# A change to a kernel

A Trainium2 kernel in raw Bass. Each change is traced through the code before it is run; then its result is given, and at the end why.

## The inputs

From the reference program:

~~~python
D_MODEL = 1024
BATCH = 1
SEQ = 512
DEPTH = 1
CHUNK = 64
EPS = 1e-6
A_HEADS = 8
A_KV_HEADS = 2
A_HEAD_DIM = 64
A_GROUP = A_HEADS // A_KV_HEADS
A_WINDOW = 128
A_WINDOW_CHUNKS = A_WINDOW // CHUNK
REL_BUCKETS = 32
REL_MAX_DIST = 128
B_HEADS = 4
B_KEY_DIM = 128
B_VAL_DIM = 128
B_CONV = 4
B_CONV_CH = 2 * B_HEADS * B_KEY_DIM + B_HEADS * B_VAL_DIM
MEM_LEN = 256
X_HEADS = 4
X_HEAD_DIM = 128
N_GROUPS = 4
EXPERTS_PER_GROUP = 8
N_EXPERTS = N_GROUPS * EXPERTS_PER_GROUP
TOP_K_IN_GROUP = 2
D_EXPERT = 256
IN_SIZES = (A_HEADS * A_HEAD_DIM, A_KV_HEADS * A_HEAD_DIM, A_KV_HEADS * A_HEAD_DIM,
            B_HEADS * B_KEY_DIM, B_HEADS * B_KEY_DIM, B_HEADS * B_VAL_DIM, B_HEADS * B_VAL_DIM,
            B_HEADS, B_HEADS, D_MODEL, D_MODEL)
IN_COLS = sum(IN_SIZES)
kernel_name = "hybrid_swa_gdn_hmoe_block"
~~~

The reference program's inputs, by name, type and shape:

~~~text
x: float32 [1, 512, 1024]
mem: float32 [1, 256, 1024]
rel_bias_table: float32 [32, 8]
norm_mix_g: float32 [1, 1024]
w_in: float32 [1, 1024, 4872]
a_sink: float32 [1, 8]
b_conv_w: float32 [1, 4, 1536]
b_A_log: float32 [1, 4]
b_dt_bias: float32 [1, 4]
b_norm_g: float32 [1, 128]
w_up_a: float32 [1, 512, 1024]
w_up_b: float32 [1, 512, 1024]
w_out: float32 [1, 1024, 1024]
norm_x_g: float32 [1, 1024]
norm_mem_g: float32 [1, 1024]
w_cq: float32 [1, 1024, 512]
w_ck: float32 [1, 1024, 512]
w_cv: float32 [1, 1024, 512]
w_co: float32 [1, 512, 1024]
norm_ffn_g: float32 [1, 1024]
w_group_router: float32 [1, 1024, 4]
b_group_router: float32 [1, 4]
w_expert_router: float32 [1, 1024, 32]
b_expert_router: float32 [1, 32]
w_exp_gate: float32 [1, 32, 1024, 256]
w_exp_up: float32 [1, 32, 1024, 256]
w_exp_down: float32 [1, 32, 256, 1024]
norm_final_g: float32 [1024]
~~~

## The kernel

This version passes the check below. Parts that the changes do not touch are left out, as marked.

~~~python
import itertools
from contextlib import ExitStack
import numpy as np
import concourse.bass as bass
from concourse import mybir
F32 = mybir.dt.float32
F32R = mybir.dt.float32r
I32 = mybir.dt.int32
ALU = mybir.AluOpType
ACT = mybir.ActivationFunctionType
AX = mybir.AxisListType.X
P = 128
# ... lines 13 to 20 left out
B_HEADS = 4
# ... lines 22 to 90 left out
def pieces_after(job):
    k = job[0]
    if k in ("kk", "tv") and job[1] % 2:
# ... lines 94 to 97 left out
def job_order():
# ... lines 99 to 109 left out
    jobs += [("ak",), ("av",)] + [("aq", j) for j in range(4)]
    def chunk_pair(a, b):
        out = []
        for kind in ("G", "kk", "tA", "qk", "tk", "tAT", "tv"):
# ... lines 114 to 119 left out
        for c in (a, b):
            out += [("u", c)] + [("o1", c)] * (c > 0) + [("S", c)] * (c < NT - 1) + [("o2", c)]
        return out
    delta = chunk_pair(0, 1) + chunk_pair(2, 3)
    pieces = [("gp", f, kk) if kk < KD - 1 else ("ga", f) for f in range(8) for kk in range(KD)]
    for job in delta:
# ... lines 126 to 131 left out
    pt = [[("pt", t, g) for g in range(4 if t else 2)] for t in range(NT)]
    jobs += sc[0] + [("gb", 0)] + sc[1] + [("gb", 1), ("gb", 2)] + pt[0] + sc[2] + [("gb", 3), ("pv", 0)]
    jobs += pt[1] + sc[3] + [("gb", 4)] + [("ty", c) for c in range(NT)] + [("pv", 1)] + pt[2] + [("gb", 5), ("pv", 2), ("gb", 6), ("gb", 7)]
    jobs += pt[3] + [("hT", "mem", t, q) for t in range(NM) for q in range(2)] + [("pv", 3)]
# ... lines 136 to 142 left out
    jobs += [("ck", 0, 0), turn[1][3], ("ck", 0, 1), ("ck", 1, 0), ("cq", 0), ("cq", 1), ("ck", 1, 1)] + [("xs", t, 0) for t in range(NT)]
    jobs += [("cq", 2), ("xp", 0, 0), ("xp", 1, 0), ("cq", 3), ("xw", 0), ("xw", 1)]
    jobs += [("xs", 0, 1), ("xs", 1, 1), ("xp", 2, 0), ("xp", 3, 0), ("xs", 2, 1), ("xw", 2), ("xw", 3), ("xp", 0, 1), ("xp", 1, 1), ("xv", 0)]
    jobs += [("xs", 3, 1), ("xp", 2, 1), ("xv", 1), ("co", 0, 0), ("xv", 2), ("co", 1, 0), ("xp", 3, 1), ("co", 0, 1), ("xv", 3)]
    turn = [[("hT", "ffn", t, q) for q in range(2)] for t in range(NT)]
    jobs += [turn[0][0], ("co", 1, 1), turn[0][1], turn[1][0], ("co", 2, 0), turn[1][1], ("rt", 0), ("co", 2, 1), ("rt", 1), ("pos", 0)]
    jobs += turn[2] + [("co", 3, 0), ("pos", 1), ("rt", 2), ("hT", "ffn", 3, 0), ("co", 3, 1), ("ra", 3), ("kr", 0), ("hT", "ffn", 3, 1), ("pos", 2), ("kr", 1), ("rt", 3)]
    jobs += [("g0", 0), ("g0", 1), ("pos", 3), ("g0", 2), ("g0", 3), ("ls",), ("gt",), ("most",)]
    return jobs
PARTIAL = ("gp", "wp", "g0", "ra", "xw")
# ... lines 153 to 159 stand in the diff
def split(job):
    return job[0] in ("conv", "z", "ak", "aq", "gp", "ga", "gb", "ua", "ub", "wp", "wo", "cq", "co")
def low_in_place(c):
    return c[0] in ("ua", "ub") or c == ("wo", 0) or (c[0] == "w_in" and (c[1] < C_BQ or c[1] >= C_GA))
def emptied_by(job):
    if job == ("g0", NT - 1):
        return "act"
    if job[0] in PARTIAL or job[0] == "kr":
        return None
    if job in COPIED_BY_DVE:
        return "dve"
    return "act" if job[0] in ON_ACT or job[:2] == ("hT", "ffn") else "dve"
def chunks_of(job):
# ... lines 173 to 177 left out
    if k == "aq":
        return [("w_in", C_AQ + 128 * (job[1] // 2))]
    if k in ("ak", "av"):
        return [("w_in", C_AK)]
    if k in ("gp", "ga"):
        return [("w_in", C_GA + 256 * (job[1] // 2))]
    if k == "gb":
# ... lines 185 to 193 left out
    if k == "cq":
        return [("cq", 256 * (job[1] // 2))]
# ... lines 196 to 198 left out
def program(nc, x, mem, rel_bias_table, norm_mix_g, w_in, a_sink, b_conv_w, b_A_log, b_dt_bias, b_norm_g,
# ... lines 200 to 206 left out
        for n, job in enumerate(j for j in jobs if emptied_by(j) == who):
            nth[job] = n + 1
    xmax_count, xsum_count, count = {}, {}, 0
    sums_after = {("xs", t, 0): [("xs", t - 1, 0)] * (t > 0) + [("xs", t, 0)] * (t == NT - 1) for t in range(NT)}
    sums_after |= {("xp", 2, 0): [("xs", 0, 1)], ("xs", 2, 1): [("xs", 1, 1), ("xs", 2, 1)], ("xs", 3, 1): [("xs", 3, 1)]}
    for job in jobs:
        if job[0] == "xs":
# ... lines 214 to 217 left out
    for job in jobs:
# ... lines 219 to 224 left out
    for job in jobs:
# ... lines 226 to 230 left out
    said = {("w_in", C_GB + 256): ("o2", NT - 1), ("ub", 0): ("cv", 0), ("cq", 0): ("wo", 1, 3), ("co", 512): ("xs", 3, 1)}
    for n in range(2, 7):
        said["w_in", C_BQ + 256 * n if n < 6 else C_BZ + 256] = ("conv", 2 * n - 3)
    for n, job in enumerate((("kk", 0), ("PX", 0, 1), ("kk", 2), ("PX", 2, 1))):
# ... lines 235 to 238 left out
    low_at = {("gb", 3) if job == ("gb", 2) else job: m for job, m in split_at.items()}
# ... lines 240 to 242 left out
    for n, job in enumerate(jobs):
        gates, routes = at["G", 0] <= n <= at["ga", 7], n >= at["ra", LAST_TILE]
        if job[0] in ("gp", "ga"):
# ... lines 246 to 252 left out
        elif job[0] in LATE_BANKS:
# ... lines 254 to 257 left out
        if job[0] in ("wp", "xw", "ra"):
            unfinished.add(bank_index[job])
        elif job[0] in ("wo", "xv") or job == ("rt", LAST_TILE):
# ... lines 261 to 267 left out
    with ExitStack() as ctx:
        def sb(name, shape, dt=F32):
            return ctx.enter_context(nc.sbuf_tensor(name, shape, dt))
        def sem(name):
            return ctx.enter_context(nc.semaphore(name))
        bank = ctx.enter_context(nc.psum_tensor("bank", [P, BANKS, 512], F32))
        xres = sb("xres", [P, NT, D])
# ... lines 275 to 306 left out
        zs = cut(NT * T, "p (i h d) -> p i h d", i=NT, h=B_HEADS)
# ... lines 308 to 311 left out
        av = cut(NT * P, "p (i t) -> p i t", i=NT)
        bias = rows[:, :, :].rearrange("p t d -> p (t d)")[:, 0:A_HEADS * A_KEYS].rearrange("p (h k) -> p h k", h=A_HEADS)
        o_flat = cut(2 * T)
        o_sb = [o_flat[:, T * c:T * c + T].rearrange("p (h l) -> p h l", h=B_HEADS) for c in range(2)]
# ... lines 316 to 318 left out
        work = {}
        work["a"] = work["w"] = cut(2 * T, "p (b h l) -> p b h l", b=2, h=B_HEADS)
        u_sb = cut(T, "p (h l) -> p h l", h=B_HEADS)
        state = cut(T, "p (h l) -> p h l", h=B_HEADS)
        xres_flat = xres[:, :, :].rearrange("p t d -> p (t d)")
        mem_rows = hT[:, 0:4, :].rearrange("p (m k) t -> p m (k t)", m=NM)
        for home, names in ((xres_flat, ("x", "at", "e", "bgk")),
                            (hT[:, :, :].rearrange("p k t -> p (k t)"), ("xt", "bv", "kd", "aqk"))):
            cut = cutter(home, KD * T)
            for name in names:
                work[name] = cut(2 * T, "p (b h l) -> p b h l", b=2, h=B_HEADS)
        work["p"] = work["e"]
        cut = cutter(rows[:, :, :].rearrange("p t d -> p (t d)"), 2 * D, A_HEADS * A_KEYS)
        diagonal, inverse, solved = cut(2 * TURN * B_HEADS), cut(P), cut(P, "p (k u r) -> p k u r", k=4, u=2)
        product = inverse.rearrange("p (k u r) -> p k u r", k=4, u=2)
        turned_rows = hT[:, :, :].rearrange("p k t -> p (k t)")[:, 0:2 * (32 * BLOCK + BLOCK)]
        o_sb += [work["bgk"][:, b] for b in range(2)]
# ... lines 336 to 339 left out
        ss_rows = [akT, av[:, :, :].rearrange("p i t -> p (i t)")]
# ... lines 341 to 368 left out
        a_log, dt_b = cut(B_HEADS), cut(B_HEADS)
# ... lines 370 to 376 left out
        rk16, neg_a, o_scale, one, neg_half = cut(16), cut(B_HEADS), cut(16), cut(1), cut(1)
# ... lines 378 to 390 left out
        before = cut(160, "p (t e) -> p t e", t=NT + 1)
# ... lines 392 to 414 left out
        def over_heads(m):
            return m.rearrange("p (o l) -> p o l", o=1).to_broadcast([P, B_HEADS, P])
        def per_head(s, c, n=P):
            return s[:, 4 * c:4 * c + 4].rearrange("p (h o) -> p h o", o=1).to_broadcast([P, B_HEADS, n])
# ... lines 419 to 442 left out
        silu_ready, sq_ready = sem("silu_ready"), sem("sq_ready")
        zth_ready, z_ready, zs_ready = sem("zth_ready"), sem("z_ready"), sem("zs_ready")
        ab_ready, ab_exp = sem("ab_ready"), sem("ab_exp")
        g_ready = sem("g_ready")
        cum_ready, cum_exp = sem("cum_ready"), sem("cum_exp")
        coef_ready = sem("coef_ready")
        diff_ready, dec_exp, dec_ready = sem("diff_ready"), sem("dec_exp"), sem("dec_ready")
# ... lines 450 to 456 stand in the diff
        merged_ready = sem("merged_ready")
        res_ready = sem("res_ready")
        grp_ready, grp_exp = sem("grp_ready"), sem("grp_exp")
        before_ready = sem("before_ready")
        oh_ready, slots_ready = sem("oh_ready"), sem("slots_ready")
        listed, list_ready, idx_ready = sem("listed"), sem("list_ready"), sem("idx_ready")
        w_rt_ready, ffn_rstd, dest_ready = sem("w_rt_ready"), sem("ffn_rstd"), sem("dest_ready")
# ... lines 464 to 480 left out
        step = {k: sem("step_" + k) for k in ("act", "dve", "pool")}
        def steps(eng, own):
# ... lines 483 to 486 left out
            def mark(ins, s=own):
                ins.then_inc(s, 1)
                count(s)
            def after(ins, s=own):
                ins.then_inc(s, 1)
                eng.wait_ge(s, count(s))
            def tell(s):
                eng.sem_inc(s, 1)
                count(s)
            return after, mark, tell, counted
        def job_done(eng, job):
            eng.wait_ge(done, at[job] + 1)
# ... lines 499 to 502 left out
        def chunk_free(eng, c):
            if c in part_of and not low_in_place(c):
                eng.wait_ge(w_lo, part_of[c] + 1)
            else:
                job_done(eng, last_use[c])
        def parts_free(eng, m):
            if before_part(m):
                job_done(eng, last_use[before_part(m)])
# ... lines 511 to 528 left out
        def half_bank(o, n):
            return o[:, 0:B_HEADS * P // 2].rearrange("p (h m b) -> p h m b", h=B_HEADS, b=LEVELS[n])
# ... lines 531 to 540 left out
        HALF = P // 2
# ... lines 542 to 551 left out
        small = [
            (cst[:, P:K_SLOT], consts[:, P:K_SLOT]), (rt[:, RT_SLOT:RT_SLOT + CAP + 2 * NT + 1], consts[:, K_SLOT:K_ALL]), (table[0:BUCKETS, :], rel_bias_table),
            (sink, everywhere(a_sink, A_HEADS)), (a_log, everywhere(b_A_log, B_HEADS)),
            (dt_b, everywhere(b_dt_bias, B_HEADS)), (gain_b, everywhere(b_norm_g, P)),
# ... lines 556 to 583 left out
        def chunk_source(c, lo):
# ... lines 585 to 590 left out
            w, width = {"w_in": (w_in, 256), "ub": (w_up_b, 512), "ck": (w_ck, 256),
                        "cv": (w_cv, 256), "cq": (w_cq, 256), "co": (w_co, 512)}[kind]
# ... lines 593 to 604 left out
        def _(sp):
# ... lines 606 to 612 left out
            for n, c in enumerate(chunks):
# ... lines 614 to 618 left out
                for v, j in itertools.product(range(2), range(2)) if interleaved(c) else []:
                    dst = chunk(c).rearrange("p (k j v c) -> p k j v c", j=2, v=2, c=HALF)[:, :, j, v, :]
                    src = w_in[0, :, c[1] + 256 * v + HALF * j:c[1] + 256 * v + HALF * j + HALF].rearrange("(k p) c -> p k c", p=P)
                    sp.dma_start(dst, src).then_inc(chunk_in[n % RING], 16)
                for lo in (0, HALF) if not interleaved(c) else []:
                    dst, src = chunk(c)[lo:lo + HALF, :].rearrange("p (k c) -> p k c", k=4 if c[0] in ("ua", "ub", "wo", "co") else 8), chunk_source(c, lo)
                    if n == 0:
                        dst, src = dst[:, 4:KD], src[:, 4:KD]
                    sp.dma_start(dst, src).then_inc(chunk_in[n % RING], 16)
                if n == RING - 1:
                    for dst, src in small:
                        sp.dma_start(dst, src).then_inc(small_in, 16)
                if n == RING + 1:
                    for dst, src in late:
                        sp.dma_start(dst, src).then_inc(late_in, 16)
                if n == place[("w_in", C_GB + 768)]:
                    job_done(sp, ("o2", NT - 1))
                    sp.dma_start(mem_rows, mem[0].rearrange("(t p) d -> p t d", p=P)).then_inc(mem_in, 16)
                if n == place[("ub", 512)]:
                    job_done(sp, ("pt", NT - 1, 3))
                    for t in range(NT):
                        sp.dma_start(xres[:, t, :], x[0, t * P:(t + 1) * P, :]).then_inc(x_in[t], 16)
                if n == place[("cq", 0)]:
# ... lines 642 to 644 left out
                if n == place[("co", 0)]:
                    job_done(sp, ("ck", 1, 1))
                    for i in range(3):
                        load_part(1, i)
            job_done(sp, ("cq", X_HEADS - 1))
# ... lines 650 to 654 left out
            job_done(sp, ("xs", NT - 1, 1))
            load_part(2, 0)
            job_done(sp, ("xv", NT - 1))
            load_part(2, 1)
            job_done(sp, ("co", NT - 1, 1))
# ... lines 660 to 701 left out
        def _(pool):
            after, _, _, _ = steps(pool, step["pool"])
            after(pool.memset(w_ab[:, :, 8:32], 0.0), cleared)
            after(pool.memset(neg_half, -0.5))
            def low_part(m):
# ... lines 707 to 711 left out
                for kk in range(0, KD, 2):
                    low, full, high = [by_row(tile)[:, kk:kk + 2, split_columns(c)] for tile in (low_of_chunk(c), chunk(c), high_of_chunk(c).bitcast(F32))]
                    after(pool.tensor_tensor(low, full, high, ALU.subtract), w_lo if kk == KD - 2 else step["pool"])
# ... lines 715 to 718 left out
            def totals(c):
                pool.wait_ge(oh_ready, 2 * c + 2)
                after(pool.tensor_tensor(before[:, c + 1, :], before[:, c, :], oh[2][:, c, :], ALU.add), before_ready)
                for j in range(2):
                    after(pool.tensor_scalar(dest_of[j][:, c, :], oh[j][:, c, :], dest_id[:, j * NT + c:j * NT + c + 1], None, ALU.mult), dest_ready if j else step["pool"])
            lead = chunk(split_chunks[0])
            pool.wait_ge(diag_ready, NT)
            for n in range(4):
                s = slice(n * CHUNK_W // 4, (n + 1) * CHUNK_W // 4)
                pool.wait_ge((lead_hi, w_hi)[n // 2], 1)
                after(pool.tensor_tensor(w_low[:, 0, s], lead[:, s], w_high[:, 0, s].bitcast(F32), ALU.subtract), w_lo if n == 3 else step["pool"])
            for t in range(NT):
                low_of_hT("mix", t)
            job_done(pool, ("hT", "mix", NT - 1, 1))
            for job in jobs:
# ... lines 734 to 749 left out
                for c in {("conv", 1): (0, 1), ("z", 1, 0): (0,), ("z", 1, 1): (1,)}.get(job, ()):
# ... lines 751 to 754 left out
                    for t in range(2):
                        after(pool.tensor_tensor(z[:, t], z[:, t], gains, ALU.mult), zs_ready if t else step["pool"])
                if job == ("aq", 0):
                    job_done(pool, ("ak",))
                    after(pool.memset(pt_prev[0:HALF, :, :], 0.0), cleared)
                if k == "G":
                    b = c % 2
                    pool.wait_ge(dec_exp, c + 1)
                    if c >= 2:
                        job_done(pool, ("tAT", c - 2))
# ... lines 765 to 770 stand in the diff
                    pr, over = prob[t][:, 2 * hp:2 * hp + 2], xstat[:, 16 * t + 12 + 2 * hp:16 * t + 14 + 2 * hp]
                    after(pool.tensor_tensor(pr, pr, over.rearrange("p (h o) -> p h o", o=1).to_broadcast([P, 2, MEM]), ALU.mult), xprob_ready)
                if k == "co" and c == 1:
                    n = 10 + job[1]
                    v, y, y2 = var[:, n:n + 1], rstd[:, n:n + 1], newton[:, n:n + 1]
                    if job[1] == LAST_TILE:
                        pool.wait_ge(squared, n + 1)
# ... lines 778 to 801 left out
            job_done(pool, ("g0", NT - 2))
# ... lines 803 to 884 left out
        def _(pe):
# ... lines 886 to 907 left out
            def emit(job):
                k, o = job[0], bank_of(job)
                oh4 = o.rearrange("p (h l) -> p h l", h=4)
# ... lines 911 to 924 left out
                if k == "hT":
                    _, phase, t, q = job
                    if phase in ("ffn", "x"):
                        job_empty(pe, ("co", t, q) if phase == "ffn" else ("wo", q, t))
                        for j in range(4):
                            ins = pe.transpose(oh4[:, j], xres[:, t, (4 * q + j) * P:(4 * q + j + 1) * P], ident)
                        return ins
                    elif phase == "mix":
                        pe.wait_ge(diag_ready, t + 1)
                        for j in range(4):
                            ins = sums(oh4[:, j], [(xres[:, t, (4 * q + j) * P:(4 * q + j + 1) * P], diag[:, t])])
                        return ins
                    pe.wait_ge(rows_ready, t + 1)
                    for j in range(4):
                        ins = pe.transpose(oh4[:, j], mem_rows[:, t, (4 * q + j) * P:(4 * q + j + 1) * P], ident)
                    return ins
                if k in ("conv", "ak", "aq", "gb"):
# ... lines 942 to 1304 left out
        def _(act):
            after, _, tell, _ = steps(act, step["act"])
            def copy(o, i, s, scale=1.0):
                after(nc.scalar.activation(o, i, ACT.Copy, scale=scale), s)
            for dst, src in first:
                act.dma_start(dst, src).then_inc(first_in, 16)
            def high_part(m):
# ... lines 1312 to 1314 left out
                copy(*(by_row(tile)[:, :, split_columns(c)] for tile in (high_of_chunk(c), chunk(c))), w_hi)
            def high_of_hT(phase, t):
                if phase == "x":
                    job_done(act, ("wo", 1, t))
                for q in range(2):
                    job_empty(act, ("hT", phase, t, q))
                    copy(h_hi[:, 4 * q:4 * q + 4, t * P:(t + 1) * P], hT[:, 4 * q:4 * q + 4, t * P:(t + 1) * P], h_hi_ready[phase])
            def norm_rows(phase, tiles, source):
                base = NORM_TILES[phase]
                for t in range(tiles):
                    dst = rows[:, t % 2, :] if phase != "mem" else o_flat
                    if phase == "mix":
                        act.wait_ge(x_in[t], 16)
                    after(nc.scalar.activation(dst, source(t), ACT.Square, accum_out=squares[:, base + t:base + t + 1]), squared)
                if phase == "mix":
                    lead = chunk(split_chunks[0])
                    for half, (landed_on, n, ready) in enumerate(((lead_in, 16, lead_hi), (chunk_in[0], 32, w_hi))):
                        s = slice(half * CHUNK_W // 2, (half + 1) * CHUNK_W // 2)
                        act.wait_ge(landed_on, n)
                        copy(w_high[:, 0, s], lead[:, s], ready)
# ... lines 1335 to 1338 left out
                for t in range(tiles):
                    after(nc.scalar.activation(source(t), source(t), ACT.Copy, scale=rstd[:, base + t:base + t + 1]), rows_ready)
# ... lines 1341 to 1345 left out
            for n, job in enumerate(jobs):
                k, o = job[0], bank_of(job)
                oh4 = o.rearrange("p (h l) -> p h l", h=4)
# ... lines 1349 to 1352 left out
                if mine:
                    job_done(act, job)
                e = emptied["act"]
                if k == "o2":
                    act.wait_ge(o_raw, c + 1)
                    for h in range(B_HEADS):
                        n = 4 * c + h
                        after(nc.scalar.activation(oh4[:, h], o_sb[c][:, h], ACT.Square, accum_out=o_stat[:, n:n + 1]), e if h == 3 else step["act"])
# ... lines 1361 to 1374 left out
                if k == "conv":
# ... lines 1376 to 1378 left out
                    after(nc.scalar.activation(conv_th[:, c % 2, :], conv_y[:, c % 2, :], ACT.Tanh, scale=0.5), th_ready)
                    if 1 <= c <= 8:
                        i = c - 1
                        act.wait_ge(silu_ready, i + 1)
                        if i >= 6:
                            job_done(act, ("ss", 0))
                        after(nc.scalar.activation(conv_sq[i % 6], qkv[:, i, :], ACT.Square), sq_ready)
                if k == "ab":
# ... lines 1387 to 1391 left out
                    after(nc.scalar.activation(beta, beta, ACT.Tanh, scale=0.5), ab_exp)
                if k == "z":
                    job_done(act, job)
                    after(nc.scalar.activation(zs_of(job), o.rearrange("p (t c) -> p t c", t=2), ACT.Tanh, scale=0.5), zth_ready)
# ... lines 1396 to 1400 left out
                if k == "aq":
                    copy(aqT[:, c, :], o, e)
                if k == "ak":
                    copy(akT, o, e)
                if k == "av":
                    copy(av[:, :, :], oh4, e)
                if k in ("ga", "gb"):
                    if k == "ga" and c == 0:
                        act.wait_ge(silu_ready, 12)
                        job_done(act, ("ss", 1))
                    after(nc.scalar.activation((gate_a if k == "ga" else gate_b)[:, c, :], o, ACT.Tanh, scale=0.5), e)
# ... lines 1412 to 1419 left out
                if k == "pt":
                    g = c
                    if g < 2:
                        copy(pt_own[:, 4 * g:4 * g + 4, :], oh4, e)
                    else:
                        copy(pt_prev[HALF:P, 4 * (g - 2):4 * (g - 2) + 4, :], oh4[HALF:P], e)
                if k == "pv":
                    copy(yaT[:, :, c * P:(c + 1) * P], oh4, e)
                if k == "G":
                    act.wait_ge(diff_ready, c + 1)
                    after(nc.scalar.activation(work["e"][:, c % 2], work["e"][:, c % 2], ACT.Exp), dec_exp)
                if k == "tA":
                    act.wait_ge(a_ready, c + 1)
                    b = c % 2
                    by_column = diagonal.rearrange("p (m s) -> p s m", s=2 * B_HEADS)[:, B_HEADS * b:B_HEADS * b + B_HEADS]
# ... lines 1435 to 1440 stand in the diff
                    act.wait_ge(coef_ready, 1)
                    if c == 0:
                        act.wait_ge(zero_out, 16)
                    for name, s in (("bgk", s_bgk), ("kd", s_kd)):
                        for h in range(B_HEADS):
                            n = 4 * c + h
                            copy(work[name][:, c % 2, h], oh4[:, h], kside_ready if name == "kd" and h == 3 else step["act"], scale=s[:, n:n + 1])
                    tell(e)
                if k == "tv":
                    for h in range(B_HEADS):
                        n = 4 * c + h
                        copy(work["bv"][:, c % 2, h], oh4[:, h], v_ready if h == 3 else step["act"], scale=s_bv[:, n:n + 1])
                    tell(e)
                if k == "w":
                    copy(work["w"][:, c % 2], oh4, e, scale=-1.0)
                if k == "u":
                    copy(u_sb[:, :, :], oh4, e)
                if k == "ty":
                    copy(ybT[:, :, c * P:(c + 1) * P], oh4, e)
                if job in (("gb", 6), ("cv", 0)):
                    n, y, need = (0, yaT, ("pv", NT - 1)) if k == "cv" else (1, ybT, ("ty", NT - 1))
                    job_empty(act, need)
                    if n == 0:
                        job_done(act, ("hT", "mem", NM - 1, 1))
                    copy(y_hi[:, 4 * n:4 * n + 4, :], y, h_hi_ready["y"])
                if k == "ua":
                    act.wait_ge(merged_ready, c + 1)
                    copy(h_hi[:, c, :], gate_a[:, c, :], h_hi_ready["m"])
                if job == ("gb", 5):
# ... lines 1470 to 1478 left out
                if k == "cq":
                    copy(cqT[:, c, :], o, e, scale=float(P) ** -0.5)
                if k == "xs":
# ... lines 1482 to 1486 left out
                    for i in range(2):
                        h, so = 2 * hp + i, 16 * t
                        n = NORM_TILES["x"] + t
                        ins = nc.scalar.activation(prob[t][:, h, :], o[:, MEM * i:MEM * i + MEM], ACT.Exp, bias=xstat[:, so + 4 + h:so + 5 + h],
                                                   scale=rstd[:, n:n + 1], accum_out=xstat[:, so + 8 + h:so + 9 + h])
                        after(ins, e if i else step["act"])
                if k == "xp" and mine:
                    if job[1] >= 2:
                        job_done(act, ("xv", job[1] - 2))
                    copy(probT[job[1] % 2][:, 2 * c:2 * c + 2, :, :].rearrange("p h m t -> p (h m) t"), oh4, e)
                if k == "xv":
                    job_done(act, job)
                    copy(h_hi[:, 0:4, c * P:(c + 1) * P], oh4, h_hi_ready["ox"])
                if k == "co" and job[1] == LAST_TILE:
                    _, t, q = job
                    job_empty(act, job)
                    job_done(act, ("xv", t))
# ... lines 1504 to 1509 left out
                if job[:2] == ("hT", "ffn"):
                    _, _, t, q = job
                    copy(x_turned[t][:, 4 * q:4 * q + 4, :], oh4, e)
                    if (t, q) == (LAST_TILE, 1):
                        act.wait_ge(ffn_rstd, NT)
                        copy(normed_row[t], xres[:, t, :], hrow_ready, scale=rstd[:, 10 + t:11 + t])
                        act.dma_start(h_rows[t * P:(t + 1) * P, :], normed_row[t]).then_inc(last_hrow_out, 16)
                if k == "rt" and c < NT - 1:
                    act.wait_ge(ffn_rstd, c + 1)
                    job_done(act, job)
                    copy(x_row[c], xres[:, c, :], hrow_ready, scale=rstd[:, 10 + c:11 + c])
                if job == ("g0", NT - 1):
                    copy(first_rows, o, e)
# ... lines 1523 to 1528 left out
            def act_experts(i, count):
                for b in range(count):
                    e1, y = i * UNROLL + b + 1, b % DEEP
                    act.wait_ge(gu_done, e1)
                    nc.scalar.activation(gate_th, bank[:, 1, 0:P], ACT.Tanh, scale=0.5).then_inc(gth_ready, 1)
# ... lines 1534 to 1548 left out
            with act.If(most > CAP):
# ... lines 1550 to 1552 left out
                for r, e, n in rounds(act):
                    act.wait_ge(more_pe, n * 4 + 3)
                    nc.scalar.activation(gate_th, bank[:, 1, 0:P], ACT.Tanh, scale=0.5).then_inc(more_gth, 1)
# ... lines 1556 to 1565 left out
        def _(dve):
            after, mark, tell, counted = steps(dve, step["dve"])
            tt, ts, stt = nc.vector.tensor_tensor, nc.vector.tensor_scalar, nc.vector.scalar_tensor_tensor
            e = emptied["dve"]
            def rsqrt(o, v, n, s=None):
# ... lines 1571 to 1573 left out
                for i in range(3):
                    after(tt(tmp, o, o, ALU.mult))
                    after(stt(out=tmp, in0=tmp, scalar=-0.5, in1=v, op0=ALU.mult, op1=ALU.mult))
                    after(stt(out=o, in0=tmp, scalar=1.5, in1=o, op0=ALU.add, op1=ALU.mult), (s if i == 2 else None) or step["dve"])
# ... lines 1578 to 1595 left out
            def silu(i):
                dve.wait_ge(th_ready, i + 1)
                after(stt(out=qkv[:, i, :], in0=conv_th[:, i % 2, :], scalar=1.0, in1=conv_y[:, i % 2, :], op0=ALU.add, op1=ALU.mult), silu_ready)
# ... lines 1599 to 1606 left out
            def choose_experts(c):
# ... lines 1608 to 1612 left out
                after(stt(out=oh[2][:, c, :], in0=iota, scalar=sel_e[:, c, 1:2], in1=oh[0][:, c, :], op0=ALU.is_equal, op1=ALU.add), oh_ready)
                after(ts(oh[1][:, c, :], iota, sel_e[:, c, 1:2], None, ALU.is_equal), oh_ready)
            def invert_blocks(pair):
                after(nc.vector.tensor_copy(solved.rearrange("p k u r -> p (k u r)"), const(K_SEED)))
                dve.wait_ge(diagonal_ready, 2 * pair + 2)
                four_times = diagonal.rearrange("p (m o s) -> p m o s", o=1, s=2 * B_HEADS).to_broadcast([P, 2 * BLOCK, 4, 2 * B_HEADS])
                after(nc.vector.transpose(turned_rows[:, 0:4 * 256], four_times))
                own_block = turned_rows.rearrange("p (o u c) -> p o u c", o=1, u=2)
                for j in range(BLOCK - 1):
                    n = BLOCK - 1 - j
                    column = own_block[:, :, :, 33 * j + 1:33 * j + 1 + n].to_broadcast([P, 4, 2, n])
                    below, under = product[:, :, :, j + 1:BLOCK], solved[:, :, :, j + 1:BLOCK]
                    after(tt(below, column, solved[:, :, :, j:j + 1].to_broadcast([P, 4, 2, n]), ALU.mult))
                    after(tt(under, under, below, ALU.subtract))
                by_system = inverse.rearrange("p (s q k) -> p k q s", s=2 * B_HEADS, q=4)
                after(nc.vector.transpose(by_system, solved.rearrange("p k u r -> p (k u r)")))
                per_chunk = inverse.rearrange("p (b h o m) -> p b h o m", b=2, h=B_HEADS, o=1)
                own = cst[:, K_BLOCK:K_BLOCK + P // BLOCK].rearrange("p (o i n) -> p o i n", o=1, n=1).to_broadcast([P, B_HEADS, P // BLOCK, BLOCK])
                for b in range(2):
                    blocks = work["x"][:, b].rearrange("p h (i m) -> p h i m", m=BLOCK)
                    after(tt(blocks, per_chunk[:, b].to_broadcast([P, B_HEADS, P // BLOCK, BLOCK]), own, ALU.mult), x0_ready)
                for b in range(2):
                    after(nc.vector.transpose(work["xt"][:, b].rearrange("p h l -> p (h l)"), work["x"][:, b].rearrange("p h l -> p (h l)")))
            for job in jobs:
                k, o, c = job[0], bank_of(job), job[-1]
                oh4 = o.rearrange("p (h l) -> p h l", h=4)
# ... lines 1639 to 1644 left out
                if job == ("gb", 1):
                    job_empty(dve, ("o2", NT - 1))
# ... lines 1647 to 1652 left out
                if job in (("gb", 1), ("gb", 3)):
                    for ch, h in itertools.product((0, 1) if job[1] == 1 else (2, 3), range(B_HEADS)):
                        n = 4 * ch + h
                        ins = stt(out=zs[:, ch, h], in0=o_sb[ch][:, h], scalar=o_scale[:, n:n + 1], in1=zs[:, ch, h], op0=ALU.mult, op1=ALU.mult)
                        mark(ins) if h < 3 else after(ins, y_ready)
                if mine and k != "rt":
                    job_done(dve, job)
# ... lines 1660 to 1662 left out
                if k == "bias":
                    after(nc.vector.tensor_copy(bias_f[0:A_HEADS, :], o[0:A_HEADS, 0:BIAS_W]), biasf_ready)
                    tell(e)
                if k == "hT" and mine:
                    _, phase, t, q = job
                    dst = (memT if phase == "mem" else hT)[:, 4 * q:4 * q + 4, t * P:(t + 1) * P]
                    after(tt(dst, oh4, gcol[phase][:, 4 * q:4 * q + 4].rearrange("p (h o) -> p h o", o=1).to_broadcast([P, 4, P]), ALU.mult), e)
# ... lines 1670 to 1676 left out
                if k == "conv":
                    y = conv_y[:, c % 2, :]
                    after(ts(y, o, tap(c, 0), None, ALU.mult))
                    for s in range(1, 4):
                        ins = stt(out=y[:, s:T], in0=o[:, 0:T - s], scalar=tap(c, s), in1=y[:, s:T], op0=ALU.mult, op1=ALU.add)
# ... lines 1682 to 1685 left out
                    tell(e)
# ... lines 1687 to 1696 left out
                if k == "ab":
# ... lines 1698 to 1700 left out
                    dtb = dt_b.rearrange("p (o h) -> p o h", o=1).to_broadcast([P, NT, B_HEADS])
                    after(tt(v(g_tok), ab[:, :, 0:4], dtb, ALU.add))
                    after(ts(sp_m, g_tok, 0.0, None, ALU.max))
                    after(stt(out=sp_n, in0=sp_m, scalar=-2.0, in1=g_tok, op0=ALU.mult, op1=ALU.add))
                    after(nc.vector.tensor_copy(v(beta), ab[:, :, 4:8]), ab_ready)
                    tell(e)
                    dve.wait_ge(ab_exp, 1)
                    after(tt(sp_m, sp_m, sp_n, ALU.add))
                    na = neg_a.rearrange("p (o h) -> p o h", o=1).to_broadcast([P, NT, B_HEADS])
# ... lines 1710 to 1712 left out
                if k == "z":
                    dve.wait_ge(zth_ready, 2 * job[1] + c + 1)
                    z = zs_of(job)
                    after(stt(out=z, in0=z, scalar=1.0, in1=o.rearrange("p (t c) -> p t c", t=2), op0=ALU.add, op1=ALU.mult), z_ready)
                    tell(e)
                if k == "gcum":
# ... lines 1719 to 1721 left out
                    tell(e)
# ... lines 1723 to 1726 left out
                    after(nc.vector.tensor_copy(v(rk16), th(var[:, 16:32])))
                    after(ts(v(s_q), th(var[:, 0:16]), float(P) ** -0.5, None, ALU.mult))
                    dve.wait_ge(cum_exp, 3)
                    after(tt(s_bk, beta, rk16, ALU.mult))
                    after(tt(s_bgk, s_bk, gam, ALU.mult))
                    after(tt(s_kd, rk16, e_kd, ALU.mult))
                    after(ts(s_bv, beta, 0.5, None, ALU.mult), coef_ready)
                if k == "sc":
# ... lines 1735 to 1740 left out
                    after(stt(out=s[:, h0:h0 + 2, :], in0=o[:, 0:2 * n].rearrange("p (h k) -> p h k", h=2), scalar=float(A_DIM) ** -0.5,
# ... lines 1742 to 1746 left out
                        after(tt(stat[:, 0:8], stat[:, 0:8], sink, ALU.max))
                        after(ts(stat[:, 8:16], stat[:, 0:8], -1.0, None, ALU.mult))
                        after(tt(stat[:, 0:8], sink, stat[:, 0:8], ALU.subtract), sub_ready)
                if k == "G":
                    b = c % 2
                    dve.wait_ge(coef_ready, 1)
                    for h in range(B_HEADS):
# ... lines 1754 to 1776 stand in the diff
                        after(tt(work["p"][:, b], oh4, over_heads(const(K_LEVEL + job[2])), ALU.mult), e)
                    elif width == HALF:
                        w = columns(xt, job[2], True)[0:HALF]
                        after(tt(w, w, half_bank(o, job[2])[0:HALF], ALU.subtract), e)
                    else:
                        w = columns(xt, job[2], True)
                        after(tt(w, w, half_bank(o, job[2]), ALU.subtract))
                        if width < TURN:
                            after(nc.vector.transpose(x.rearrange("p h l -> p (h l)"), xt.rearrange("p h l -> p (h l)")), e)
                        else:
                            for lo in (0, HALF):
                                even, odd = slice(lo, lo + TURN), slice(lo + TURN, lo + HALF)
                                after(nc.vector.transpose(x[odd, :, even], xt[even, :, odd]), e if lo else step["dve"])
                if k == "o1":
                    after(tt(o_sb[c], oh4, per_head(gam, c), ALU.mult), o1_ready)
                    tell(e)
                if k == "o2":
                    job_done(dve, job)
                    if c == 0:
                        after(nc.vector.tensor_copy(o_sb[0], oh4), o_raw)
                    else:
                        after(tt(o_sb[c], o_sb[c], oh4, ALU.add), o_raw)
                if k == "S":
                    if c == 0:
                        after(nc.vector.tensor_copy(state[:, :, :], oh4), state_ready)
                    else:
                        after(tt(state[:, :, :], state[:, :, :], per_head(e_last, c), ALU.mult))
                        after(tt(state[:, :, :], state[:, :, :], oh4, ALU.add), state_ready)
                    tell(e)
                if k in ("ua", "ub"):
                    job_empty(dve, ("g" + k[1], c))
                    g = (gate_a if k == "ua" else gate_b)[:, c, :]
                    after(stt(out=g, in0=g, scalar=1.0, in1=o, op0=ALU.add, op1=ALU.mult), e)
# ... lines 1810 to 1816 left out
                if k == "wo":
# ... lines 1818 to 1820 left out
                    xs = xres[:, t, 512 * n:512 * n + 512]
                    after(stt(out=xs, in0=o, scalar=0.5, in1=xs, op0=ALU.mult, op1=ALU.add), e)
                if job in (("gb", 6), ("cv", 0)):
# ... lines 1824 to 1826 left out
                if job in COPIED_BY_DVE:
                    job_done(dve, ("xw", job[1] - 2))
                    after(nc.vector.tensor_copy(probT[job[1] % 2][:, 0:2, :, :].rearrange("p h m t -> p (h m) t"), oh4), e)
                if k == "xv":
                    dve.wait_ge(h_hi_ready["ox"], c + 1)
                    s = (slice(0, P), slice(0, 4), slice(c * P, (c + 1) * P))
                    after(tt(h_lo[s], oh4, h_hi[s].bitcast(F32), ALU.subtract), e)
# ... lines 1834 to 1840 left out
                if k == "gb" and c == 5:
                    rms(NORM_TILES["mem"], NM, rstd_ready)
                if k == "xs":
                    _, t, hp = job
                    job_done(dve, job)
# ... lines 1846 to 1852 left out
                if k == "co":
                    _, t, n = job
                    xs = xres[:, t, 512 * n:512 * n + 512]
                    after(tt(xs, xs, o, ALU.add), e)
                    if (t, n) == (LAST_TILE, 1):
                        choose_experts(t - 1)
                if k == "rt":
# ... lines 1860 to 1862 left out
                    job_done(dve, job)
                    r = rstd[:, 10 + c:11 + c]
                    after(stt(out=l_g[:, c, 0:GROUPS], in0=o[:, 0:GROUPS], scalar=r, in1=b_grp, op0=ALU.mult, op1=ALU.add))
                    after(stt(out=l_e[:, c, :], in0=o[:, GROUPS:36], scalar=r, in1=b_exp, op0=ALU.mult, op1=ALU.add))
                    tell(e)
# ... lines 1868 to 1872 left out
                    after(stt(out=le, in0=pen.rearrange("p (g o) -> p g o", o=1).to_broadcast([P, GROUPS, PER_GROUP]), scalar=BIG, in1=le, op0=ALU.mult, op1=ALU.add))
                    if c != LAST_TILE - 1:
                        choose_experts(c)
                if k == "pos":
                    after(ts(first_at[:, c, :], slot_iota, o[:, 0:1], oh[2][:, c, 0:1], ALU.is_equal, ALU.mult), first_slots)
                    for j in range(2):
                        after(stt(out=junk_e, in0=oh[j][:, c, :], scalar=1.0, in1=o[:, 0:EXPERTS], op0=ALU.mult, op1=ALU.mult, accum_out=pos_f[j][:, c:c + 1]))
                    tell(e)
                    for j in range(2):
                        after(ts(at_slot[j][:, c, :], slot_iota, pos_f[j][:, c:c + 1], None, ALU.is_equal), list_ready if j else step["dve"])
                if k == "gt":
                    by_half = lambda tile: tile.rearrange("p (h j) s -> p h j s", h=2)
                    after(tt(by_half(xgT[:, 0, :, :]), o.rearrange("p (j h s) -> p h j s", j=4, h=2), by_half(first_gain_slots), ALU.mult), turned_sb)
                    tell(e)
                if k == "ls":
                    after(ts(junk_e[0:CAP, :], o[0:CAP, 0:EXPERTS], float(T - PAD), -float(T), ALU.is_ge, ALU.mult))
                    after(stt(out=idx_all[0:CAP, :], in0=o[0:CAP, 0:EXPERTS], scalar=float(PAD), in1=junk_e[0:CAP, :], op0=ALU.add, op1=ALU.add), idx_ready)
                    after(ts(y_all, o[:, 0:EXPERTS], 2.0, half_id, ALU.mult, ALU.add), idx_ready)
                    tell(e)
                if k == "most":
# ... lines 1893 to 1897 left out
                    for j in range(2):
                        after(stt(out=slot_f[j], in0=pos_f[j], scalar=float(EXPERTS), in1=sel_e[:, :, j], op0=ALU.mult, op1=ALU.add))
# ... lines 1900 to 1902 left out
                    tell(e)
# ... lines 1904 to 1919 left out
            def dve_experts(i, count):
                for b in range(count):
# ... lines 1922 to 1928 left out
                    nc.vector.scalar_tensor_tensor(out=gated, in0=gate_th, scalar=1.0, in1=bank[:, 1, 0:P], op0=ALU.add, op1=ALU.mult).then_inc(step["dve"], 1)
                    dve.wait_ge(step["dve"], e1 + counted[step["dve"].name])
# ... lines 1931 to 1937 left out
            counted[step["dve"].name] += EXPERTS
# ... lines 1939 to 1991 left out
~~~

## The check

Each version is built for the chip and then run in the instruction-level simulator with its race detector on. The run must end, and the outputs must be finite and agree with the reference within bounds. A version can fail by a data race, a semaphore race, a deadlock, NaN or inf, wrong values, a read of memory that it has not written, or a refusal by the build. The simulator fills memory that was never written with NaN and refuses most reads of bytes that still belong to an earlier tile.

## Change 1, to the kernel above

~~~diff
--- before.py
+++ after.py
@@ -153,7 +153,7 @@
 LATE_BANKS = {"g0": 0, "gt": 0, "ls": 3, "most": 4, "kr": 6}
 EXP_AT = {("sc", 0, 3): 0, ("sc", 1, 3): 1, ("sc", 3, 0): 2, ("pt", 2, 3): 3}
 SOFTMAX_AT = {("gb", 1): 0, ("sc", 2, 0): 1, ("sc", 3, 0): 2, ("gb", 5): 3}
-ON_ACT = {"o2", "tAT", "tk", "tv", "w", "u", "ty", "ga", "gb", "pt", "pv", "aq", "ak", "av", "cq", "xs", "xp"}
+ON_ACT = {"o2", "qk", "tAT", "tk", "tv", "w", "u", "ty", "ga", "gb", "pt", "pv", "aq", "ak", "av", "cq", "xs", "xp"}
 COPIED_BY_DVE = (("xp", 2, 0), ("xp", 3, 0))
 LAST_TILE = NT - 1
 X_POOL = 2
@@ -450,7 +450,7 @@
         ap_ready = sem("ap_ready")
         a_ready = sem("a_ready")
         diagonal_ready, x0_ready = sem("diagonal_ready"), sem("x0_ready")
-        aqk_ready, kside_ready, v_ready = sem("aqk_ready"), sem("kside_ready"), sem("v_ready")
+        scored, aqk_ready, kside_ready, v_ready = sem("scored"), sem("aqk_ready"), sem("kside_ready"), sem("v_ready")
         o1_ready, o_raw, y_ready, state_ready = sem("o1_ready"), sem("o_raw"), sem("y_ready"), sem("state_ready")
         sub_ready, p_exp, sum_ready, prob_ready = sem("sub_ready"), sem("p_exp"), sem("sum_ready"), sem("prob_ready")
         xmax_ready, xprob_ready = sem("xmax_ready"), sem("xprob_ready")
@@ -765,6 +765,10 @@
                     after(pool.tensor_tensor(work["a"][:, b], work["e"][:, b], over_heads(const(K_STRICT)), ALU.mult), dec_ready)
                     for own in range(2) if b else ():
                         after(pool.tensor_tensor(work["e"][:, own], work["e"][:, own], over_heads(const(K_INCL)), ALU.mult), dec_ready)
+                if k == "qk":
+                    pool.wait_ge(scored, c + 1)
+                    scores = work["aqk"][:, c % 2]
+                    after(pool.tensor_tensor(scores, scores, work["e"][:, c % 2], ALU.mult), aqk_ready)
                 if k == "xs":
                     _, t, hp = job
                     pool.wait_ge(xmax_ready, xsum_count[job])
@@ -1435,6 +1439,13 @@
                     for lo in range(0, P, TURN):
                         own = slice(lo, lo + TURN)
                         copy(by_column[own], work["a"][own, b, :, own], diagonal_ready if lo == P - TURN else step["act"])
+                if k == "qk":
+                    if c >= 2:
+                        job_done(act, ("o2", c - 2))
+                    for h in range(B_HEADS):
+                        n = 4 * c + h
+                        copy(work["aqk"][:, c % 2, h], oh4[:, h], scored if h == 3 else step["act"], scale=rk16[:, n:n + 1])
+                    tell(e)
                 if k == "tAT":
                     copy(work["at"][:, c % 2], oh4, e)
                 if k == "tk":
@@ -1754,23 +1765,25 @@
                         ins = ts(work["e"][:, b, h], oh4[:, h], g_cum[:, 4 * c + h:4 * c + h + 1], 0.0, ALU.subtract, ALU.min)
                         mark(ins) if h < 3 else after(ins, diff_ready)
                     tell(e)
-                if k in ("kk", "qk"):
-                    b, dst, dec = c % 2, *(("x", "a") if k == "kk" else ("aqk", "e"))
-                    dve.wait_ge(dec_ready, 4 * (c // 2) + b + (1 if k == "kk" else 3))
+                if k == "kk":
+                    b = c % 2
+                    dve.wait_ge(dec_ready, 4 * (c // 2) + b + 1)
                     for h in range(B_HEADS):
-                        ins = stt(out=work[dst][:, b, h], in0=oh4[:, h], scalar=rk16[:, 4 * c + h:4 * c + h + 1], in1=work[dec][:, b, h], op0=ALU.mult, op1=ALU.mult)
-                        mark(ins) if h < 3 else after(ins, ap_ready if k == "kk" else aqk_ready)
+                        ins = stt(out=work["x"][:, b, h], in0=oh4[:, h], scalar=rk16[:, 4 * c + h:4 * c + h + 1], in1=work["a"][:, b, h], op0=ALU.mult, op1=ALU.mult)
+                        mark(ins) if h < 3 else after(ins, ap_ready)
                     tell(e)
-                    if k == "qk" and b:
-                        invert_blocks(c // 2)
                 if k == "tA":
                     for h in range(B_HEADS):
                         ins = stt(out=work["a"][:, c % 2, h], in0=oh4[:, h], scalar=s_bk[:, 4 * c + h:4 * c + h + 1], in1=ident, op0=ALU.mult, op1=ALU.subtract)
                         mark(ins) if h < 3 else after(ins, a_ready)
                     tell(e)
+                    if c % 2:
+                        invert_blocks(c // 2)
                 if k in ("P", "PX"):
                     b, width = job[1] % 2, LEVELS[job[2]]
                     x, xt = work["x"][:, b], work["xt"][:, b]
+                    if job[::2] == ("P", 0):
+                        dve.wait_ge(aqk_ready, c + 1)
                     if k == "P" and width == HALF:
                         after(nc.vector.tensor_copy(work["p"][HALF:P, b, :, 0:HALF], half_bank(o, job[2])[HALF:P, :, 0]), e)
                     elif k == "P":
~~~

### Trace

1. The hunks, in order.
 - `ON_ACT` gains `"qk"`: the qk PSUM bank is now emptied by ACT, so the `nth` counts move.
 - A new semaphore `scored`.
 - Pool gains a `qk` branch: wait `scored`, multiply `work["aqk"][:, c % 2]` by `work["e"][:, c % 2]` in place, increment `aqk_ready`.
 - ACT gains a `qk` branch: four scaled copies from PSUM into `work["aqk"]`, then `tell(e)`.
 - DVE loses qk and its `dec_ready` wait. `invert_blocks` moves from odd qk to odd tA. `P` at level 0 gains a wait on `aqk_ready`.

2. `ON_ACT`. `emptied_by(("qk", c))` now returns "act", and `nth` is rebuilt from that function. ACT ends with one `tell(e)`. DVE no longer matches the job, so its counter drops the same entries. Four increments leave DVE and four join ACT. The counts balance.

3. ACT operands. Source is `oh4[:, h]` in PSUM, destination SBUF, scale `rk16[:, n:n + 1]`, a [128,1] operand. The Trainium skill's ScalarE page allows PSUM input and per-partition scales. Is `rk16` ordered for ACT, when `act.wait_ge(coef_ready, 1)` stands only in tk? At `G`, ACT waits `diff_ready`, which DVE raises after `dve.wait_ge(coef_ready, 1)`. The write of `rk16` precedes that, so it is ordered.

4. Reuse of `aqk`. For c = 2, ACT waits `job_done(act, ("o2", 0))`; for c = 3, `("o2", 1)`. By its name and slot index, o2 is the consumer of the masked scores; the PE line is left out. PE must finish it before slot 0 or 1 is overwritten. For c = 0 and 1, `aqk` lies over hT columns 3072 to 4095; ACT follows DVE work and PE's qk by semaphore. Earlier hidden readers cannot be checked further.

5. Pool operands. Both are SBUF, so the rule that GpSimd has no PSUM access is met. Pool waits `scored` at c + 1: 1, 2, 3, 4. ACT raises it once per chunk, on h = 3, after waiting for each of the earlier copies through `step["act"]`. Pool's read of `e` follows its own K_INCL multiply, which `after` waits on. The removed DVE wait `4 * (c // 2) + b + 3` had covered that multiply; on Pool the order is its own. `aqk_ready` still rises once per chunk, now from Pool alone.

6. `invert_blocks` at odd tA. For pair 0 it waits `diagonal_ready` 2. ACT raises the second at tA(1) after `a_ready` 2, which DVE raised just before. No cycle. Does it overwrite an `x` still being read? DVE's `job_done` for tA(1) puts PE's tA reads behind it. The old position was also ahead of tk, tAT and tv in the kind order `("G", "kk", "tA", "qk", "tk", "tAT", "tv")`; qk is the only kind newly crossed, and its printed evacuation takes `rk16` and `e`, not `x`. For pair 1, tA(3) done on PE puts the previous pair's `xt` readers behind. This holds.

7. Deadlock at Pool's new wait. Pool at qk(c) needs ACT's qk(c), which needs PE's qk(c) and, for c of 2 or more, o2(c - 2). Those lie earlier in the list, and o2(c - 2) needs the previous pair's `aqk_ready`, already raised. Pool's low-part placement is left out; no printed line forms a cycle.

8. Alias of `e`. `work["p"] = work["e"]`, so DVE's `after(tt(work["p"][:, b], oh4, ...), e)` at P overwrites the same bytes that Pool reads as `work["e"][:, c % 2]` at qk. In the old code DVE itself read `e` at qk, so its own queue and waits ordered the overwrite. Now only the new line can: `if job[::2] == ("P", 0): dve.wait_ge(aqk_ready, c + 1)`.

9. What is `c` there? DVE binds `k, o, c = job[0], bank_of(job), job[-1]`. P jobs have three fields: `b, width = job[1] % 2, LEVELS[job[2]]`, with the chunk in `job[1]` and the level in `job[2]`. `job[::2] == ("P", 0)` selects field 2 equal to 0, so `c = job[-1] = 0`. By hand:
 - P(0, 0): wait 1, needed 1.
 - P(1, 0): wait 1, needed 2.
 - P(2, 0): wait 1, needed 3.
 - P(3, 0): wait 1, needed 4.
The wait is satisfied for good after chunk 0. Other branches confirm that `c` is the last field: z uses `2 * job[1] + c + 1`.

10. Does another path order Pool's read of `e[1]` before P(1, 0)? DVE waits for PE's P result. Its visible inputs are `x` (DVE, `x0_ready`) and `at` (ACT, at tAT). ACT's tAT comes after ACT's qk copy, but ACT raises `scored` and never waits for Pool's product. Bank emptying of qk is ACT's too. `diagonal_ready` comes from ACT. The printed consumer side of `aqk_ready` on DVE is only this wait. Pool's next delta signal, `dec_ready` of G, belongs to the next pair: it can order nothing before P(1, 0), and none follows qk(3).

11. Could interleaved gate pieces give an accidental edge through `w_lo`? Pool's placement of low parts is left out. Such an edge would have to fall between qk and P(·, 0) on PE for chunks 1, 2 and 3 alike; no printed line shows it. The long `invert_blocks` and ACT chains may make the overlap rare in time, so Pool usually finishes first. Timing is not a semaphore, and values could come out right while the detector still sees an unordered read and write.

12. Weighing. Counts, operands, moved inversion and slot reuse close. The level-0 wait takes the level where the chunk is needed, leaving Pool's read of `e` unordered against DVE's write of `p` for chunks 1 to 3. The first failure is forecast as a data race in SBUF at P(1, 0).

Verdict before the run: it fails with a data race (chance of passing: 8 in 100).

### Result

The version failed with a data race.

~~~text
RaceCondition: Single-core race (core 0)
WRITE(xres) without proper synchronization with prior op READ(xres) which is Pool instruction #81, but this WRITE is only synchronized with Pool instructions through #80.
Prior Instruction I-676 :  PL TensorTensor wait:S[scored]>=2 out=[dt.float32@hT_set+3584:[[4096, 128], [1, 512]]] in=[dt.float32@hT_set+3584:[[4096, 128], [1, 512]], dt.float32@xres_set+2560:[[4096, 128], [1, 512]]] op=AluOpType.mult  update:S[aqk_ready]++1
Current Instruction I-8198 : DVE TensorTensor wait:S[aqk_ready]>=1 out=[dt.float32@xres_set+2560:[[4096, 128], [1, 512]]] in=[dt.float32@bank_set+1536:[[4096, 128], [1, 512]], dt.float32@cst_set+640:[[1740, 128], [0, 4], [1, 128]]] op=AluOpType.mult  update:S[emptied_dve]++1
~~~

## Trying a fix

Step 9 found this fault. The message's DVE write with `wait:S[aqk_ready]>=1` is P(1, 0) overwriting `work["p"]`; Pool #81, which waits `scored` >= 2, is qk(1) reading the same `xres_set+2560`. The chunk stands in `job[1]`, so the wait needs `job[1] + 1`.

~~~diff
--- before.py
+++ after.py
@@ -1784,5 +1784,5 @@
                     x, xt = work["x"][:, b], work["xt"][:, b]
                     if job[::2] == ("P", 0):
-                        dve.wait_ge(aqk_ready, c + 1)
+                        dve.wait_ge(aqk_ready, job[1] + 1)
                     if k == "P" and width == HALF:
                         after(nc.vector.tensor_copy(work["p"][HALF:P, b, :, 0:HALF], half_bank(o, job[2])[HALF:P, :, 0]), e)
~~~

The level-0 waits become 1, 2, 3 and 4, each counting Pool's product of the same chunk before DVE writes `p`. Pool raises the counts in order, and qk of a pair needs nothing from its P jobs, so no cycle shows. The same waits put the next pair's write of `e` at G behind Pool's reads. The remaining risk is a left-out Pool wait, or a hidden access touched by moving `invert_blocks`. Chance of passing: 88 in 100.

The patched version passed the check.

The run confirms that waits of 1, 2, 3 and 4 close the race and that the moved `invert_blocks` and the new Pool branch pass together; neither was tested alone, and the patched version was not run on a chip. The patch cures the fault and keeps the whole change. It gives up only the overlap of Pool's product with the same chunk's level-0 `P` write, which the alias forbids. No other printed place needs mending.

## Why change 1 failed

A write that overwrites bytes must be ordered behind every earlier read of them on another engine, by a wait, direct or through a chain of waits, on a count that cannot be reached before those reads complete. The Trainium skill's overview gives the ground: engines synchronize only through semaphores. Before the change DVE read `e` at qk itself, and its own later waits ordered the `P` write behind that read.

A chip has the same hazard. Whether `e` would be overwritten early in a given run is a matter of timing (not run).

The trace in hindsight. The forecast was right. Step 9 decided it, with step 8's alias. Step 10's search for another path and step 11's doubt about `w_lo` rested partly on left-out lines; the message settles both for chunk 1, since DVE is ordered with Pool only through #80. The patched version differs only in this wait, so the doubts in steps 4, 6 and 7 about slot reuse, the moved inversion and deadlock met no failure in that run.

To carry over. When a reader of an aliased buffer moves to another engine, find the wait that orders the next overwrite and evaluate its count for each job, checking which tuple field the variable holds.
